# A change to a kernel

A Trainium2 kernel in raw Bass. Each change is traced through the code before it is run; then its result is given, and at the end why.

## The inputs

From the reference program:

~~~python
D_MODEL = 1024
BATCH = 1
SEQ = 256
DEPTH = 2
HEAD_DIM = 64
N_MIX_HEADS = 12
SWA_KV_HEADS = 3
SWA_WINDOW = 128
DIL_GROUPS = ((128, 1), (512, 4), (2048, 16))
DIL_HEADS = 4
MAX_DIL = 16
N_MEM = 256
MEM_HEADS = 4
BLOCK = 128
N_BUCKETS = 32
MAX_DISTANCE = 2048
D_FF = 3584
N_EXPERTS = 8
TOP_K = 2
EPS = 1e-5
NEG = -1e30
SWA_IN = N_MIX_HEADS * HEAD_DIM + 2 * SWA_KV_HEADS * HEAD_DIM + MEM_HEADS * HEAD_DIM
DIL_IN = len(DIL_GROUPS) * 3 * DIL_HEADS * HEAD_DIM + MEM_HEADS * HEAD_DIM
SWA_CAT = N_MIX_HEADS * HEAD_DIM + MEM_HEADS * HEAD_DIM
DIL_CAT = DIL_HEADS * HEAD_DIM + MEM_HEADS * HEAD_DIM
kernel_name = "hybrid_swa_sink_dilated_moe_trunk"
_drawn_inputs = setup_inputs
def setup_inputs(seed: int = 0) -> dict:
    key = jax.random.key(seed)
    ks = iter(jax.random.split(key, 32))
    f32 = jnp.float32
    n_even, n_odd = (DEPTH + 1) // 2, DEPTH // 2
    def nrm(shape, scale):
        return jax.random.normal(next(ks), shape, f32) * scale
    def gain(shape):
        return 1.0 + nrm(shape, 0.02)
    d = D_MODEL
    return {
        "x": nrm((BATCH, SEQ, d), 1.0),
        "mem": nrm((BATCH, N_MEM, d), 1.0),
        "rel_bias_table": nrm((N_BUCKETS, N_MIX_HEADS), 0.2),
        "mem_norm": gain((d,)),
        "norm_mix": gain((DEPTH, d)),
        "norm_ffn": gain((DEPTH, d)),
        "final_norm": gain((d,)),
        "swa_w_in": nrm((n_even, d, SWA_IN), d ** -0.5),
        "swa_sinks": nrm((n_even, N_MIX_HEADS), 0.5),
        "swa_w_mem_kv": nrm((n_even, d, 2 * MEM_HEADS * HEAD_DIM), d ** -0.5),
        "swa_w_out": nrm((n_even, SWA_CAT, d), SWA_CAT ** -0.5),
        "dil_w_in": nrm((n_odd, d, DIL_IN), d ** -0.5),
        "dil_w_mem_kv": nrm((n_odd, d, 2 * MEM_HEADS * HEAD_DIM), d ** -0.5),
        "dil_w_out": nrm((n_odd, DIL_CAT, d), DIL_CAT ** -0.5),
        "ffn_gate": nrm((n_even, d, D_FF), d ** -0.5),
        "ffn_up": nrm((n_even, d, D_FF), d ** -0.5),
        "ffn_down": nrm((n_even, D_FF, d), D_FF ** -0.5),
        "router": nrm((n_odd, d, N_EXPERTS), d ** -0.5),
        "moe_gate": nrm((n_odd, N_EXPERTS, d, D_FF), d ** -0.5),
        "moe_up": nrm((n_odd, N_EXPERTS, d, D_FF), d ** -0.5),
        "moe_down": nrm((n_odd, N_EXPERTS, D_FF, d), D_FF ** -0.5),
    }
def setup_inputs(seed=0):
    import zlib
    import numpy as np
    out = dict(_drawn_inputs(seed))
    spreads = {}
    factors = {'mem_norm': 6.672,
     'norm_mix': 5.164,
     'final_norm': 7.513,
     'swa_sinks': 6.37,
     'norm_ffn': 3.579}
    for name, (base, spread) in spreads.items():
        noise = np.random.default_rng([zlib.crc32(name.encode()), seed]).standard_normal(out[name].shape)
        drawn = base * np.exp(spread * noise) if base else spread * noise
        out[name] = __import__('jax').numpy.asarray(drawn.astype(out[name].dtype))
    for name, factor in factors.items():
        out[name] = (out[name] * factor).astype(out[name].dtype)
    return out
~~~

## The kernel

This version passes the check below. Parts that the changes do not touch are left out, as marked.

~~~python
from contextlib import ExitStack
import numpy as np
import concourse.bass as bass
from concourse import mybir
F32 = mybir.dt.float32
F32R = mybir.dt.float32r
I32 = mybir.dt.int32
ACT = mybir.ActivationFunctionType
ALU = mybir.AluOpType
AX = mybir.AxisListType
P = 128
D = 1024
SEQ = 256
TILES = SEQ // P
KT = D // P
DFF = 3584
FCH = 512
STEPS = DFF // FCH
FT = FCH // P
NE = 8
HD = 64
NH = 12
MH = 4
ITEMS = NH + MH
# ... lines 25 to 27 left out
RAW = 6
HIS = 4
LOS = 3
UNIT = 2048
SWA_IN = 1408
DIL_IN = 2560
HALF = P // 2
PAIRS = NE // 2
COLS = 2 * NE
RLEN = 3 * P
CHUNKS = (
    [("mk0", 512, 8, 0), ("mk1", 512, 8, 0)]
    + [("si", min(512, SWA_IN - o), 8, o) for o in range(0, SWA_IN, 512)]
    + [("so", 512, 8, o) for o in range(0, D, 512)]
    + [("di", 512, 8, o) for o in range(0, DIL_IN, 512)]
    + [("do", 512, 4, o) for o in range(0, D, 512)]
)
FFN_UNITS = STEPS * 6
PAIR_UNITS = 2 * FFN_UNITS
ROUNDS = PAIR_UNITS // RAW
def plan_units():
    first, n, ffn = [], 0, None
    for name, _, rows, _ in CHUNKS:
        if name == "di" and ffn is None:
            ffn, n = n, n + FFN_UNITS
        first.append(n)
        n += rows // 4
# ... lines 55 to 60 stand in the diff
TR0 = [sum(TR_BANKS[:i]) for i in range(len(TR_BANKS) + 1)]
T_MEM, T_MIX0, T_CAT0, T_FFN0, T_MIX1, T_CAT1, T_ROUTE = range(7)
# ... lines 63 to 89 left out
        layer, g = (0, 0) if n == 0 else (1, n - 1)
# ... lines 91 to 98 left out
    e, _, cols = w.shape
# ... lines 100 to 112 left out
def free(ap, *dims):
    return bass.AP(ap.tensor, ap.offset, [list(ap.ap[0])] + [list(d) for d in dims])
def trunk(nc, x, mem, rel_bias_table, mem_norm, norm_mix, norm_ffn, final_norm, swa_w_in, swa_sinks,
# ... lines 116 to 127 left out
    with ctx:
        def sb(name, shape, dt=F32, scope=ctx):
            return scope.enter_context(nc.sbuf_tensor(name, shape, dt))
        def sem(name):
            return ctx.enter_context(nc.semaphore(name))
        raw = sb("raw", [P, RAW, UNIT])
        whi = sb("whi", [P, HIS, UNIT], F32R)
        wlo = sb("wlo", [P, LOS, UNIT], F32R)
        h = sb("h", [P, TILES, D])
# ... lines 137 to 146 stand in the diff
        yhi_b = sb("yhi_b", [P, D], F32R)
# ... lines 148 to 150 left out
        ident, anti, before, ones, iota1 = (mats[:, i * P:(i + 1) * P] for i in range(5))
# ... lines 152 to 157 left out
        with ExitStack() as mix:
            proj = sb("proj", [P, TILES, DIL_IN], scope=mix)
            bias = sb("bias", [P, NH, SEQ], scope=mix)
            probs = sb("probs", [P, 3, 512], scope=mix)
            oraw = sb("oraw", [P, TILES, ITEMS, HD], scope=mix)
            sm = sb("sm", [P, 512], scope=mix)
        with ExitStack() as glu:
# ... lines 165 to 168 left out
            nhi = sb("nhi", [P, TILES, D], F32R, scope=glu)
            nlo = sb("nlo", [P, TILES, D], F32R, scope=glu)
# ... lines 171 to 177 stand in the diff
            low_sums = sb("low_sums", [P, FCH], F32R, scope=glu)
            rt = sb("rt", [P, 728], scope=glu)
            rw = sb("rw", [P, KT, NE], scope=glu)
            pos = sb("pos", [P, TILES, COLS], scope=glu)
# ... lines 182 to 191 left out
        ps = ctx.enter_context(nc.psum_tensor("ps", [P, 8, 512], F32))
# ... lines 193 to 200 left out
        raw_full = [sem(f"raw_full{i}") for i in range(RAW)]
        hi_ready, lo_ready, units_done = sem("hi_ready"), sem("lo_ready"), sem("units_done")
        table_one, rows_mm, rows_sb, rows_out, bias_in = (
            sem("table_one"), sem("rows_mm"), sem("rows_sb"), sem("rows_out"), sem("bias_in"))
        sq_done, std_done, rstd_done, hn_done = sem("sq_done"), sem("std_done"), sem("rstd_done"), sem("hn_done")
        tr_done, xhi_ready, xlo_ready = sem("tr_done"), sem("xhi_ready"), sem("xlo_ready")
        chunk_done, ev_act, ev_dve, y0_done = sem("chunk_done"), sem("ev_act"), sem("ev_dve"), sem("y0_done")
        qkT_done, qk_ready, s_done, nmr_done, nm_ready = (
# ... lines 209 to 215 stand in the diff
        zero_set, ffn_added = sem("zero_set"), sem("ffn_added")
        xtf_ready, logit_done, top_in, top_exp, rank_in, rank_done, comb_ready, table_ready = (
# ... lines 218 to 225 stand in the diff
        silu_b, act_b, turned_b, thi_b, tlo_b = sem("silu_b"), sem("act_b"), sem("turned_b"), sem("thi_b"), sem("tlo_b")
        pairs_ready, y_half = sem("pairs_ready"), sem("y_half")
        yhi_ready, ylo_ready, sc_done, h_added = sem("yhi_ready"), sem("ylo_ready"), sem("sc_done"), sem("h_added")
        part_sq, part_ms = sem("part_sq"), sem("part_ms")
# ... lines 230 to 238 left out
        def kv(layer, i, t, col):
            src = proj[:, t, col:col + HD] if i < NH else memkv[:, layer, t, col:col + HD]
# ... lines 241 to 255 stand in the diff
        def token_banks(op, t):
            n = TR_BANKS[op] // TILES
            return [(t * n + i, i) for i in range(n)]
        def part(x3, half, t):
# ... lines 260 to 268 left out
        def small_t(part):
            return thi[:, :, P + HALF * part:P + HALF * (part + 1)]
        def small_turned():
# ... lines 272 to 279 stand in the diff
            col = 768 - CHUNKS[C_SI + 1][3]
            return dst, free(ps[:, 4 + 2 * ((C_SI + 1) % 2) + t, col:col + 1], (HD, 3), (0, 2), (1, HD))
# ... lines 282 to 393 left out
        def _(act):
# ... lines 395 to 402 left out
            def cut_upto(n):
                while nxt[0] < n:
                    cut(nxt[0], 0)
                    nxt[0] += 1
# ... lines 407 to 441 left out
            def chunk_out(c, dst):
                k = source_norm(c)
                cut_upto(FIRST[c] + CHUNKS[c][2] // 4 + 2)
                act.wait_ge(rstd_done, 2 * k + 1)
                act.wait_ge(chunk_done, c + 1)
                if c == C_SI + 1:
                    act.activation(*keys_twice(0), ACT.Copy, scale=rstd[:, 2 * k:2 * k + 1])
                act.activation(dst, ps[:, chunk_bank(c, 0), 0:CHUNKS[c][1]], ACT.Copy, scale=rstd[:, 2 * k:2 * k + 1])\
                    .then_inc(ev_act, 1)
            def attention(layer):
                base = ITEMS * layer
                for n in range(ITEMS + 1):
                    if n < ITEMS and n % 2 == 0:
                        pair = (base + n) // 2
# ... lines 456 to 461 stand in the diff
                        act.wait_ge(nm_ready, base + i + 1)
# ... lines 463 to 508 left out
            act.wait_ge(units_done, FIRST[C_SI])
            xT_hi(T_MIX0, 0)
            for layer in range(2):
                act.wait_ge(rows_mm, layer + 1)
                act.activation(rows[:, layer, :], ps[0:NH, 4 + layer, 0:RLEN], ACT.Copy, scale=8.0).then_inc(rows_sb, 1)
            chunk_out(1, memkv[:, 1, 0, :])
# ... lines 515 to 522 stand in the diff
                xT_hi(T_CAT0, t)
# ... lines 524 to 528 left out
            for t in range(TILES):
                act.wait_ge(ev_dve, DVE_EV[C_SO + 1] - 1 + t)
# ... lines 531 to 562 left out
            for t in range(TILES):
# ... lines 564 to 571 stand in the diff
            xT_hi(T_CAT1, 1)
            preload(ACT.Sqrt)
            def route_root(t):
                act.wait_ge(ev_dve, DVE_EV[-1] - 2 + 2 * t)
# ... lines 576 to 591 left out
            cut_upto(MOE0 + 3)
# ... lines 593 to 603 stand in the diff
                act.activation(gate[:, :], ps[:, B_GATE, 0:2], ACT.Copy).then_inc(put_now, 1)
            def y_hi(odd, b):
                dst = (yhi, yhi_b)[odd]
                act.activation(dst[:, b * 512:(b + 1) * 512], ps[:, B_Y[odd][b], :], ACT.Copy, scale=gate[:, odd:odd + 1])\
                    .then_inc(yhi_ready, 1)
            def large_silu(pair, s, unit):
                act.wait_ge(units_done, unit)
                act.activation(silu[:, 0, :], ps[:, B_GA, :], ACT.Silu).then_inc(silu_a, 1)
# ... lines 612 to 615 left out
            def low_sums_of(part, unit):
                act.wait_ge(units_done, unit)
                act.activation(low_sums[:, :], ps[:, (B_UB, B_GB)[part], :], ACT.Copy).then_inc(low_out, 1)
            def small_silu(pair, s):
                act.wait_ge(folded, STEPS * pair + s + 1)
                act.activation(silu[:, 1, :], ps[:, B_GB, :], ACT.Silu).then_inc(silu_b, 1)
# ... lines 622 to 633 stand in the diff
                    for b in range(2):
# ... lines 635 to 664 left out
                    small_silu(pair, s)
                cut(MOE0 + PAIR_UNITS - 2, r)
                if final:
# ... lines 668 to 677 stand in the diff
            with act.Fori(0, middle) as k:
# ... lines 679 to 681 left out
            act.wait_ge(units_done, pair_unit(middle + 1, PAIR_UNITS - 3))
# ... lines 683 to 700 left out
        def _(dve):
# ... lines 702 to 713 left out
            def cut_upto(n):
                while nxt[0] < n:
                    cut(nxt[0], 0)
                    nxt[0] += 1
# ... lines 718 to 722 left out
            def gained(k, t, src, signal, value):
                dve.wait_ge(signal, value)
                wait_gain(k)
                dve.tensor_tensor(hn[:, t, :], src[:, t, :], gain[:, k % 2, :], ALU.mult).then_inc(hn_done, 1)
# ... lines 727 to 729 left out
            def norm(k, t, src):
                root(k, t)
                dve.wait_ge(rstd_done, 2 * k + t + 1)
# ... lines 733 to 740 stand in the diff
            def mem_lo(half):
                dve.wait_ge(mem_gain_ready, 1)
                for t in range(TILES):
                    b = 2 * t + half
                    dve.wait_ge(xhi_ready, TILES * half + t + 1)
                    for j in range(4):
                        kt = 4 * half + j
                        cols = slice(t * P, (t + 1) * P)
# ... lines 749 to 752 left out
            def chunk_out(c, dst):
                k = source_norm(c)
                own = rstd[:, 2 * k + 1:2 * k + 2]
                cut_upto(FIRST[c] + CHUNKS[c][2] // 4 + 2)
                dve.wait_ge(rstd_done, 2 * k + 2)
                dve.wait_ge(units_done, FIRST[c] + CHUNKS[c][2] // 4)
                if c == C_SI + 1:
                    dve.tensor_scalar(*keys_twice(1), own, None, ALU.mult)
                dve.tensor_scalar(dst, ps[:, chunk_bank(c, 1), 0:CHUNKS[c][1]], own, None, ALU.mult).then_inc(ev_dve, 1)
# ... lines 762 to 772 left out
            def attention(layer, factors, weights):
                base = ITEMS * layer
                for n in range(1, ITEMS + 3):
                    i = n - 1
                    if i < ITEMS:
# ... lines 778 to 792 left out
                            last.then_inc(nmr_done, 1)
# ... lines 794 to 799 stand in the diff
# ... lines 800 to 802 left out
                    if n in (7, 11, 15):
                        g = (n - 7) // 4
                        dve.wait_ge(o_done, 4 * (4 * layer + g + 1))
                        dve.tensor_copy(oraw[:, :, 4 * g:4 * g + 4, :].rearrange("p q i d -> p q (i d)"),
# ... lines 807 to 813 stand in the diff
                dve.tensor_tensor(dst.rearrange("p (i d) -> p i d", i=MH),
                                  ps[:, 7, t * SEQ:(t + 1) * SEQ].rearrange("p (i d) -> p i d", i=MH),
                                  free(sm[:, 108 + 16 * t:109 + 16 * t], (1, MH), (0, HD)), ALU.mult)\
                    .then_inc(cat_done, 1)
# ... lines 818 to 892 left out
            cut_upto(6)
# ... lines 894 to 908 stand in the diff
            cut_upto(FFN0 + 1)
# ... lines 910 to 955 left out
            cut_upto(FIRST[C_DI] + 2)
# ... lines 957 to 965 stand in the diff
                o = oraw[:, t, :, :].rearrange("p i d -> p (i d)")
# ... lines 967 to 1023 left out
            link(dve.tensor_tensor(one3, free(count_rank[:, 0:1], (0, NE), (1, NE)),
                                   free(job_rank[:, 0:1], (1, NE), (0, NE)), ALU.is_equal))
# ... lines 1026 to 1034 stand in the diff
                link(dve.tensor_tensor(number, one3, free(expert_no[:, 0:1], (0, NE), (1, NE)), ALU.mult))
# ... lines 1036 to 1058 left out
            def build_pick(pair):
# ... lines 1060 to 1072 stand in the diff
                    dve.wait_ge(yhi_ready, 4 * pair + 2 * odd + 1 + b)
# ... lines 1074 to 1093 left out
            def small_tlo(pair, s):
                dve.wait_ge(thi_b, STEPS * pair + s + 1)
                dve.tensor_tensor(small_t(1), small_turned(), small_t(0).bitcast(F32), ALU.subtract).then_inc(tlo_b, 1)
            def experts(pair, first=False, final=False):
# ... lines 1098 to 1129 left out
                large_tlo(pair, STEPS - 1)
# ... lines 1131 to 1146 stand in the diff
            dve.wait_ge(pairs_ready, 1)
# ... lines 1148 to 1153 left out
            def add_half(b, t):
                cols = slice(b * 512, (b + 1) * 512)
# ... lines 1156 to 1167 left out
        def _(pe):
            def three(dst, ahi, alo, bhi, blo, start, stop):
                pe.matmul(dst, ahi, bhi, start=start, stop=False)
                pe.matmul(dst, ahi, blo, start=False, stop=False)
                return pe.matmul(dst, alo, bhi, start=False, stop=stop)
            def keep_warm(bank, n):
                for _ in range(n):
                    pe.matmul(ps[:, bank, 0:SEQ], ident, mats[:, 0:SEQ], start=True, stop=True)
# ... lines 1176 to 1181 stand in the diff
                        dst, src = ps[:, b, j * P:(j + 1) * P], rows_[:, t, kt * P:(kt + 1) * P]
# ... lines 1183 to 1187 left out
            def chunk(c, op=None, between=None, by_tile=False, at=0, by_unit=False):
                _, width, rows_, _ = CHUNKS[c]
                if c >= 2:
                    pe.wait_ge(ev_act, ACT_EV[c - 2])
                    pe.wait_ge(ev_dve, DVE_EV[c - 2])
                n_units = rows_ // 4
                if by_unit or op is None and not by_tile:
# ... lines 1195 to 1200 stand in the diff
                        pe.wait_ge(lo_ready, u + 1)
                    if by_unit:
# ... lines 1203 to 1208 stand in the diff
                        cols = slice(j * width, (j + 1) * width)
                        if u == 0 and j < 3:
                            pe.wait_ge(first_lo, j + 1)
                        elif u == 0:
                            pe.wait_ge(lo_ready, 1)
                        last = three(dst, xhi[:, kt, t * P:(t + 1) * P], xlo[:, kt, t * P:(t + 1) * P],
                                     whi[:, u % HIS, cols], wlo[:, u % LOS, cols], kt == 0, kt == 4 * n_units - 1)
                    if t == TILES - 1:
                        last.then_inc(units_done, 1)
                    elif i == n_units - 1:
# ... lines 1219 to 1227 stand in the diff
                        for t in range(TILES):
                            pe.transpose(ps[:, 0, t * P:(t + 1) * P], proj[:, t, q:q + 2 * HD], anti)
                        for t in range(TILES):
                            if layer == 0 and n < NH:
                                keys = proj[:, t, K2 + n // 4 * 2 * HD:K2 + (n // 4 + 1) * 2 * HD]
                            else:
                                keys = proj[:, t, k:k + 2 * HD] if n < NH else memkv[:, layer, t, k:k + 2 * HD]
# ... lines 1235 to 1241 stand in the diff
                        pe.wait_ge(qk_ready, pair + 1)
                        if 2 <= i <= NH:
# ... lines 1244 to 1249 stand in the diff
                            for k in range(2):
                                half = slice(k * HD, (k + 1) * HD)
                                dst = ps[:, score_bank(i + k), qb * w0:qb * w0 + nk]
                                last = pe.matmul(dst, qk[half, pair % 2, qb * P:(qb + 1) * P],
                                                 qk[half, pair % 2, SEQ:SEQ + nk], start=True, stop=True)
# ... lines 1255 to 1261 stand in the diff
                        wait(pe, pT_ready, base + i - 1)
# ... lines 1263 to 1289 left out
            def unit_in(c, rounds, tiles, bank, half, first_tile_done=None):
                pe.wait_ge(lo_ready, c + RAW * rounds + 1)
                for t in range(tiles):
                    last = in_tile(c, rounds, t, bank, half)
                    if first_tile_done is not None and t == 0:
                        last.then_inc(first_tile_done, 1)
                last.then_inc(units_done, 1)
# ... lines 1297 to 1344 left out
            pe.wait_ge(ev_act, ACT_EV[0])
            pe.wait_ge(ev_dve, DVE_EV[0])
# ... lines 1347 to 1350 left out
            chunk(C_SI, T_MIX0)
# ... lines 1352 to 1365 stand in the diff
            for t in range(TILES):
                for i in range(2):
                    pe.wait_ge(lo_ready, FFN0 + i + 1)
                    pe.wait_ge(xlo_ready, TR0[T_FFN0] + 2 * t + i + 1)
                    last = in_tile(FFN0 + i, 0, t, B_U, i)
                    if t == 1:
                        last.then_inc(units_done, 1)
# ... lines 1373 to 1389 left out
            for t in range(TILES):
                pe.wait_ge(tlo_ready, EV_MOE - 1 + t)
                for i in range(2):
# ... lines 1393 to 1395 left out
                    if t == 1:
                        last.then_inc(units_done, 1)
# ... lines 1398 to 1400 left out
                        norm_transposed(3, T_MIX1, 0)
# ... lines 1402 to 1410 stand in the diff
            keep_warm(2, 3)
            pe.wait_ge(ev_act, ACT_EV[C_DO - 1])
            pe.wait_ge(ev_dve, DVE_EV[C_DO - 1])
            for t in range(TILES):
                for c in (C_DO, C_DO + 1):
                    u = FIRST[c]
                    pe.wait_ge(lo_ready, u + 1)
                    pe.wait_ge(xlo_ready, TR0[T_CAT1] + t + 1)
                    for kt in range(4):
                        cols = slice(kt * 512, (kt + 1) * 512)
# ... lines 1421 to 1442 left out
            pe.matmul(ps[:, B_RANK, NE:2 * NE], ones, sel[0], start=True, stop=False)
# ... lines 1444 to 1468 stand in the diff
                src = ((yhi, ylo), (yhi_b, ylo_b))[odd][lo]
# ... lines 1470 to 1483 left out
            def scatter_last(pair):
# ... lines 1485 to 1490 left out
                for b in range(2):
                    pe.wait_ge(yhi_ready, 4 * pair + 3 + b)
# ... lines 1493 to 1504 stand in the diff
                        last = pe.matmul(ps[0:HALF, bank, :], own, lo, start=False, stop=False)
# ... lines 1506 to 1508 left out
                last.then_inc(units_done, 1)
            def small_products(c, half, j, b, stop, begin=False):
                ft = 2 * half + j
                cols = slice(j * D + b * 512, j * D + b * 512 + 512)
# ... lines 1513 to 1540 left out
            def small_turn(pair, s):
                pe.wait_ge(act_b, STEPS * pair + s + 1)
                for j in range(FT):
                    last = pe.transpose(ps[:, B_GB, j * P:(j + 1) * P], act_h[:, 1, j * P:(j + 1) * P], ident)
                last.then_inc(turned_b, 1)
# ... lines 1546 to 1550 left out
            def large_out(c, rounds, half, final=False, begin=False):
                unit_out(c, rounds, [(thi[:, :, 0:P], tlo[:, :, 0:P])], half, final, begin)
# ... lines 1553 to 1562 stand in the diff
                    small_in(MOE0 + 4 + i, r, B_UB, i)
# ... lines 1564 to 1570 left out
                fold(pair, 0, 1)
# ... lines 1572 to 1584 stand in the diff
                        small_in(c + 6 + i, rs, B_GB, i)
                    if begin:
                        pe.wait_ge(put_now, 2 * pair + 2)
# ... lines 1588 to 1591 left out
                    for i in range(2):
                        small_out(c + 10 + i, rs, i, begin=begin)
# ... lines 1594 to 1619 stand in the diff
            with pe.Fori(0, middle) as k:
# ... lines 1621 to 1644 left out
~~~

## The check

Each version is built for the chip and then run in the instruction-level simulator with its race detector on. The run must end, and the outputs must be finite and agree with the reference within bounds. A version can fail by a data race, a semaphore race, a deadlock, NaN or inf, wrong values, a read of memory that it has not written, or a refusal by the build. The simulator fills memory that was never written with NaN and refuses most reads of bytes that still belong to an earlier tile.

## Change 1, to the kernel above

~~~diff
--- before.py
+++ after.py
@@ -55,6 +55,7 @@
     return first, ffn, n
 FIRST, FFN0, MOE0 = plan_units()
 C_SI, C_SO, C_DI, C_DO = 2, 5, 7, 12
+LAST_IN = (C_SO - 1, C_DO - 1)
 ACT_EV = [sum(CHUNKS[i][0] not in ("so", "do") for i in range(c + 1)) for c in range(len(CHUNKS))]
 DVE_EV = [sum(2 if CHUNKS[i][0] in ("so", "do") else 1 for i in range(c + 1)) for c in range(len(CHUNKS))]
 TR_BANKS = [4, 4, 4, 4, 4, 2, 4]
@@ -137,10 +138,11 @@
         hn = sb("hn", [P, TILES, D])
         with ExitStack() as attending:
             qk = sb("qk", [P, 2, 512], scope=attending)
-        xhi = sb("xhi", [P, KT, SEQ], F32R)
         with ExitStack() as attending:
+            sb("under_xhi", [P, KT, SEQ], scope=attending)
             probsT = sb("probsT", [P, 2, 512], scope=attending)
-        xlo = sb("xlo", [P, KT, SEQ], F32R)
+        xx = sb("xx", [P, 2, KT, SEQ], F32R)
+        xhi, xlo = xx[:, 0, :, :], xx[:, 1, :, :]
         gain = sb("gain", [P, 2, D])
         with ExitStack() as until_routing:
             memkv = sb("memkv", [P, 2, TILES, 512], scope=until_routing)
@@ -171,7 +173,6 @@
             yhi = sb("yhi", [P, D], F32R, scope=glu)
             ylo = sb("ylo", [P, D], F32R, scope=glu)
             zero = sb("zero", [P, 512], F32R, scope=glu)
-            pick = sb("pick", [P, TILES, 2, P], F32R, scope=glu)
             put = sb("put", [P, 2, SEQ], F32R, scope=glu)
             gate = sb("gate", [P, 2], scope=glu)
             lower = sb("lower", [P, HALF], F32R, scope=glu)
@@ -209,7 +210,8 @@
             sem("qkT_done"), sem("qk_ready"), sem("s_done"), sem("nmr_done"), sem("nm_ready"))
         p_ready, pT_done, pT_ready, o_done, o_out = (
             sem("p_ready"), sem("pT_done"), sem("pT_ready"), sem("o_done"), sem("o_out"))
-        fexp_in, fexp_out, cat_done = sem("fexp_in"), sem("fexp_out"), sem("cat_done")
+        fexp_in, fexp_out, cat_done, heads_mixed = (
+            sem("fexp_in"), sem("fexp_out"), sem("cat_done"), sem("heads_mixed"))
         dve_chain = sem("dve_chain")
         g_done, silu_ready, act_ready, t_done, thi_ready, tlo_ready = (
             sem("g_done"), sem("silu_ready"), sem("act_ready"), sem("t_done"), sem("thi_ready"), sem("tlo_ready"))
@@ -218,8 +220,8 @@
             sem("xtf_ready"), sem("logit_done"), sem("top_in"), sem("top_exp"), sem("rank_in"), sem("rank_done"),
             sem("comb_ready"), sem("table_ready"))
         nhi_ready, nlo_ready = sem("nhi_ready"), sem("nlo_ready")
-        pick_ready, gx_done, put_done, gxhi, gxlo, put_now = (
-            sem("pick_ready"), sem("gx_done"), sem("put_done"), sem("gxhi"), sem("gxlo"), sem("put_now"))
+        pick_ready, gx_done, put_done, gx_out, put_now = (
+            sem("pick_ready"), sem("gx_done"), sem("put_done"), sem("gx_out"), sem("put_now"))
         silu_a, act_a, turned_a, thi_a, tlo_a = (
             sem("silu_a"), sem("act_a"), sem("turned_a"), sem("thi_a"), sem("tlo_a"))
         lower_set, low_out, folded = sem("lower_set"), sem("low_out"), sem("folded")
@@ -241,15 +243,18 @@
             return src
         B_U, B_G, B_Y = (0, 1), (2, 3), ((4, 5), (6, 7))
         B_UA, B_GA, B_UB, B_GB = 0, 2, 1, 3
-        B_X, B_PUT, B_GATE, B_SC, B_SC_LAST = (0, 1, 2, 3), 4, 5, (4, 5, 6, 7), (0, 1, 2, 3)
+        B_X, B_X_FIRST = (0, 1, 2, 3, 0, 1, 2, 3), (0, 1, 2, 3, 4, 5, 6, 7)
+        B_PUT, B_GATE, B_SC, B_SC_LAST = 4, 5, (4, 5, 6, 7), (0, 1, 2, 3)
         B_LG, B_RANK = (4, 6), 5
         def score_bank(i):
-            return 3 + i % 3
+            return (3, 5, 4)[i % 3]
         def normed(k, t):
             return 2 * (k - 1) + t + 1
         def source_norm(c):
             return 0 if c < C_SI else 1 if c < C_SO else 3
         def chunk_bank(c, t):
+            if c in LAST_IN and t == 1:
+                return 7
             return 4 + 2 * t + (c - C_DI) % 2 if C_DI <= c < C_DO else 4 + 2 * (c % 2) + t
         def uses(c, rounds):
             return c // RAW + 1 + rounds
@@ -272,8 +277,13 @@
             return ps[:, B_GB, :].rearrange("p (k t) -> p k t", k=FT)[:, :, 0:HALF]
         def pair_unit(pair, i):
             return MOE0 + PAIR_UNITS * pair + i + 1
-        def two(bank):
-            return ps[:, bank, :].rearrange("p (k t) -> p k t", k=2)
+        GX = 2 * P + 2 * HALF
+        gathered = free(xx[:, 0, 0, 0:1], (GX, KT), (1, GX))
+        LARGE_HI, LARGE_LO = slice(0, P), slice(P + 2 * HALF, GX)
+        SMALL_HI, SMALL_BOTH = slice(P, P + HALF), slice(P, P + 2 * HALF)
+        pick = free(xx[:, 1, KT // 2, 0:1], (P + 3 * HALF, TILES), (1, P + 3 * HALF))
+        def picks_of(t, odd):
+            return pick[:, t, HALF:HALF + P] if odd == 0 else pick[:, t, HALF + P:3 * HALF + P]
         K2 = SWA_IN
         def keys_twice(t):
             dst = free(proj[:, t, K2:K2 + 1], (2 * HD, 3), (HD, 2), (1, HD))
@@ -456,6 +466,9 @@
                         act.wait_ge(qkT_done, pair + 1)
                         wait(act, s_done, base + n - 2)
                         act.activation(qk[:, pair % 2, :], ps[:, 0, :], ACT.Copy).then_inc(qk_ready, 1)
+                    if n == 0:
+                        c = LAST_IN[layer]
+                        chunk_out(c, proj[:, 0, CHUNKS[c][3]:CHUNKS[c][3] + CHUNKS[c][1]])
                     if n >= 1:
                         i = n - 1
                         bank = score_bank(i)
@@ -515,8 +528,9 @@
             xT_hi(T_MIX0, 1)
             chunk_out(C_SI, proj[:, 0, 0:CHUNKS[C_SI][1]])
             preload(ACT.Exp)
-            for c in range(C_SI + 1, C_SO):
+            for c in range(C_SI + 1, LAST_IN[0]):
                 chunk_out(c, proj[:, 0, CHUNKS[c][3]:CHUNKS[c][3] + CHUNKS[c][1]])
+            cut_upto(FIRST[LAST_IN[0]] + 4)
             act.wait_ge(rows_out, 32)
             attention(0)
             for t in range(TILES):
@@ -564,8 +578,9 @@
                 act.wait_ge(ffn_added, 2 * t + 2)
                 norm_root(3, t, h)
             preload(ACT.Exp)
-            for c in range(C_DI, C_DO):
+            for c in range(C_DI, LAST_IN[1]):
                 chunk_out(c, proj[:, 0, CHUNKS[c][3]:CHUNKS[c][3] + CHUNKS[c][1]])
+            cut_upto(FIRST[LAST_IN[1]] + 4)
             attention(1)
             xT_hi(T_CAT1, 0)
             cut_upto(MOE0 + 1)
@@ -593,11 +608,10 @@
             act.wait_ge(top_in, 1)
             act.activation(rt[:, 160:176], rt[:, 160:176], ACT.Exp).then_inc(top_exp, 1)
             preload(ACT.Silu)
-            def gather_hi(pair):
-                for b in range(4):
-                    act.wait_ge(gx_done, 4 * pair + b + 1)
-                    act.activation(xhi[:, 2 * b:2 * b + 2, 0:P + HALF], two(B_X[b])[:, :, 0:P + HALF], ACT.Copy)\
-                        .then_inc(gxhi, 1)
+            def gather_out(pair, n, banks=B_X):
+                act.wait_ge(gx_done, 4 * pair + n + 1)
+                b = banks[2 * n]
+                act.activation(gathered[:, 2 * n:2 * n + 2, :], ps[:, b:b + 2, 0:GX], ACT.Copy).then_inc(gx_out, 1)
             def put_out(pair):
                 act.wait_ge(put_done, pair + 1)
                 act.activation(put[:, :, :].rearrange("p o t -> p (o t)"), ps[:, B_PUT, :], ACT.Copy).then_inc(put_now, 1)
@@ -622,12 +636,16 @@
             def small_thi(pair, s):
                 act.wait_ge(turned_b, STEPS * pair + s + 1)
                 act.activation(small_t(0), small_turned(), ACT.Copy).then_inc(thi_b, 1)
+            def next_rows(pair):
+                for n in range(1, 3):
+                    gather_out(pair + 1, n)
+                act.wait_ge(units_done, pair_unit(pair, PAIR_UNITS - 3))
+                for b in range(2):
+                    y_hi(0, b)
+                gather_out(pair + 1, 3)
             def experts(pair, first=False, final=False):
                 r = ROUNDS * pair
                 if not first:
-                    act.wait_ge(units_done, pair_unit(pair - 1, PAIR_UNITS - 3))
-                    for b in range(2):
-                        y_hi(0, b)
                     cut(MOE0 + 1, r)
                     cut(MOE0 + 2, r)
                     act.wait_ge(units_done, pair_unit(pair - 1, PAIR_UNITS - 1))
@@ -668,10 +686,12 @@
                     small_thi(pair, STEPS - 1)
                 cut(MOE0 + PAIR_UNITS - 1, r)
                 if not final:
+                    small_thi(pair, STEPS - 1)
+                    gather_out(pair + 1, 0)
                     cut(MOE0 + PAIR_UNITS, r)
-                    small_thi(pair, STEPS - 1)
-                    gather_hi(pair + 1)
-            gather_hi(0)
+                    next_rows(pair)
+            for n in range(4):
+                gather_out(0, n, B_X_FIRST)
             experts(0, first=True)
             act.wait_ge(pairs_ready, 1)
             middle = act.value_load(jobs_i[0:1, 0:1], min_val=PAIRS - 2, max_val=2 * PAIRS - 2)
@@ -733,8 +753,10 @@
                 wait_gain(k)
                 dve.scalar_tensor_tensor(hn[:, t, :], src[:, t, :], rstd[:, 2 * k + t:2 * k + t + 1],
                                          gain[:, k % 2, :], ALU.mult, ALU.mult).then_inc(hn_done, 1)
-            def xT_lo(op, t):
+            def xT_lo(op, t, halves=(0, 1)):
                 for b, half in token_banks(op, t):
+                    if half not in halves:
+                        continue
                     dve.wait_ge(xhi_ready, TR0[op] + b + 1)
                     dve.tensor_tensor(part(xlo, half, t), four(b), part(xhi, half, t).bitcast(F32), ALU.subtract)\
                         .then_inc(xlo_ready, 1)
@@ -794,6 +816,9 @@
                         dve.wait_ge(nmr_done, 2 * (base + i + 1))
                         dve.tensor_scalar(free(sm[:, 32 + i:33 + i], (16, 2)), free(sm[:, i:i + 1], (16, 2)), -0.125,
                                           None, ALU.mult).then_inc(nm_ready, 1)
+                    if n == 2:
+                        c = LAST_IN[layer]
+                        chunk_out(c, proj[:, 1, CHUNKS[c][3]:CHUNKS[c][3] + CHUNKS[c][1]])
                     i = n - 3
                     if 0 <= i < ITEMS:
                         dve.wait_ge(pT_done, base + i + 1)
@@ -807,7 +832,9 @@
                                         ps[:, 6 + g % 2, :].rearrange("p (q c) -> p q c", q=2)).then_inc(o_out, 1)
                     if n == NH + 1:
                         factors()
-                weights()
+                    if n == ITEMS + 1:
+                        weights()
+            def memory_weights():
                 link(dve.reciprocal(wts[:, :, NH:], den[:, :, NH:]))
             def memory_out(layer, t, dst):
                 dve.wait_ge(o_done, 4 * (4 * layer + 4))
@@ -894,15 +921,23 @@
             xT_lo(T_MIX0, 0)
             chunk_out(1, memkv[:, 1, 1, :])
             xT_lo(T_MIX0, 1)
-            for c in range(C_SI, C_SO):
+            for c in range(C_SI, LAST_IN[0]):
                 chunk_out(c, proj[:, 1, CHUNKS[c][3]:CHUNKS[c][3] + CHUNKS[c][1]])
+            cut_upto(FIRST[LAST_IN[0]] + 4)
             attention(0, factors0, weights0)
-            for t in range(TILES):
-                dve.tensor_tensor(hn[:, t, 0:NH * HD].rearrange("p (i d) -> p i d", i=NH), oraw[:, t, 0:NH, :],
-                                  free(sm[:, 96 + 16 * t:97 + 16 * t], (1, NH), (0, HD)), ALU.mult)
-                memory_out(0, t, hn[:, t, NH * HD:])
-            for t in range(TILES):
-                xT_lo(T_CAT0, t)
+            def heads_out(t, a, b):
+                return dve.tensor_tensor(hn[:, t, a * HD:b * HD].rearrange("p (i d) -> p i d", i=b - a), oraw[:, t, a:b, :],
+                                         free(sm[:, 96 + 16 * t + a:97 + 16 * t + a], (1, b - a), (0, HD)), ALU.mult)
+            heads_out(0, 0, 8).then_inc(heads_mixed, 1)
+            heads_out(0, 8, NH)
+            memory_weights()
+            memory_out(0, 0, hn[:, 0, NH * HD:])
+            heads_out(1, 0, 8).then_inc(heads_mixed, 1)
+            xT_lo(T_CAT0, 0, (0,))
+            heads_out(1, 8, NH)
+            memory_out(0, 1, hn[:, 1, NH * HD:])
+            xT_lo(T_CAT0, 0, (1,))
+            xT_lo(T_CAT0, 1)
             cut_upto(FIRST[C_SO + 1] + 2)
             for t in range(TILES):
                 chunk_add(C_SO, t)
@@ -957,9 +992,11 @@
             xT_lo(T_MIX1, 1)
             for t in range(TILES):
                 root(3, t)
-            for c in range(C_DI, C_DO):
+            for c in range(C_DI, LAST_IN[1]):
                 chunk_out(c, proj[:, 1, CHUNKS[c][3]:CHUNKS[c][3] + CHUNKS[c][1]])
+            cut_upto(FIRST[LAST_IN[1]] + 4)
             attention(1, factors1, weights1)
+            memory_weights()
             for t in range(TILES):
                 link(dve.tensor_tensor(oraw[:, t, 0:NH, :], oraw[:, t, 0:NH, :],
                                        free(sm[:, 96 + 16 * t:97 + 16 * t], (1, NH), (0, HD)), ALU.mult))
@@ -1026,9 +1063,10 @@
             link(dve.tensor_tensor(place, twice, free(rt[:, 368:369], (NE, 2), (0, NE), (1, NE)), ALU.mult))
             link(dve.tensor_reduce(pos[:, :, 0:NE], place, AX.X, ALU.add))
             def make_pick(t, col):
-                dve.tensor_scalar(pick[:, t, 0, :], iota1, pos[:, t, col(0)], None, ALU.is_equal).then_inc(pick_ready, 1)
-                dve.tensor_scalar(pick[:, t, 1, :].rearrange("p (r s) -> p r s", r=2), free(iota1[:, 0:1], (0, 2), (1, HALF)),
+                dve.tensor_scalar(pick[:, t, 0:HALF], iota1[:, 0:HALF], pos[:, t, col(1)], None, ALU.is_equal)
+                dve.tensor_scalar(picks_of(t, 1).rearrange("p (r s) -> p r s", r=2), free(iota1[:, 0:1], (0, 2), (1, HALF)),
                                   pos[:, t, col(1)], None, ALU.is_equal).then_inc(pick_ready, 1)
+                dve.tensor_scalar(picks_of(t, 0), iota1, pos[:, t, col(0)], None, ALU.is_equal).then_inc(pick_ready, 1)
             for t in range(TILES):
                 make_pick(t, lambda odd: slice(odd, odd + 1))
             def expert_numbers():
@@ -1060,13 +1098,6 @@
                 dve.wait_ge(put_done, pair)
                 for t in range(TILES):
                     make_pick(t, lambda odd: bass.ds(2 * pair + odd, 1))
-            def gather_lo(pair):
-                for b in range(4):
-                    dve.wait_ge(gxhi, 4 * pair + b + 1)
-                    k = slice(2 * b, 2 * b + 2)
-                    dve.tensor_tensor(xlo[:, k, 0:P], two(B_X[b])[:, :, 0:P], xhi[:, k, 0:P].bitcast(F32), ALU.subtract)
-                    dve.tensor_tensor(xhi[:, k, P + HALF:2 * P], two(B_X[b])[:, :, P + HALF:2 * P],
-                                      xhi[:, k, P:P + HALF].bitcast(F32), ALU.subtract).then_inc(gxlo, 1)
             def y_lo(pair, odd):
                 hi, lo = ((yhi, ylo), (yhi_b, ylo_b))[odd]
                 for b in range(2):
@@ -1131,16 +1162,11 @@
                 cut(MOE0 + PAIR_UNITS - 3, r)
                 small_mul(pair, STEPS - 1)
                 cut(MOE0 + PAIR_UNITS - 2, r)
-                if final:
-                    small_tlo(pair, STEPS - 1)
+                small_tlo(pair, STEPS - 1)
                 cut(MOE0 + PAIR_UNITS - 1, r)
                 if not final:
                     cut(MOE0 + PAIR_UNITS, r)
-                    small_tlo(pair, STEPS - 1)
-                    gather_lo(pair + 1)
             expert_numbers()
-            cut_upto(MOE0 + 2)
-            gather_lo(0)
             cut_upto(MOE0 + 3)
             combine_gates()
             experts(0, first=True)
@@ -1176,6 +1202,12 @@
             def transpose_x(op, t):
                 turned = op in (T_CAT0, T_CAT1)
                 for b, half in token_banks(op, t):
+                    if op == T_CAT0 and half == 0:
+                        pe.wait_ge(heads_mixed, t + 1)
+                    elif op == T_CAT0:
+                        if t == 0:
+                            keep_warm(4, 2)
+                        pe.wait_ge(cat_done, t + 1)
                     for j in range(4):
                         kt = 4 * half + j
                         rows_ = memx if op == T_MEM else hn
@@ -1195,6 +1227,8 @@
                     order = [(i, t) for i in range(n_units) for t in range(TILES)]
                 else:
                     order = [(i, t) for t in range(TILES) for i in range(n_units)]
+                if c in LAST_IN:
+                    order = order[:-1]
                 for step, (i, t) in enumerate(order):
                     u = FIRST[c] + i
                     if u > 0:
@@ -1203,6 +1237,8 @@
                         pe.wait_ge(xlo_ready, TR0[op] + step + 1)
                     elif op is not None:
                         pe.wait_ge(xlo_ready, TR0[op] + t * n_units + i + 1)
+                    if c in LAST_IN and (i, t) == (0, 1):
+                        pe.wait_ge(ev_dve, DVE_EV[c - 1])
                     dst = ps[:, chunk_bank(c, t), 0:width]
                     for j in range(4):
                         kt = 4 * i + j
@@ -1219,9 +1255,20 @@
                         last.then_inc(chunk_done, 1)
                     if step == at and between is not None:
                         between()
+            def rest_of_chunk(c, first, end):
+                width, u = CHUNKS[c][1], FIRST[c] + 1
+                for j in range(first, end):
+                    cols = slice(j * width, (j + 1) * width)
+                    last = three(ps[:, chunk_bank(c, 1), 0:width], xhi[:, 4 + j, P:2 * P], xlo[:, 4 + j, P:2 * P],
+                                 whi[:, u % HIS, cols], wlo[:, u % LOS, cols], False, j == 3)
+                if end == 4:
+                    last.then_inc(units_done, 1)
             def attention(layer):
                 base = ITEMS * layer
                 for n in range(ITEMS + 4):
+                    if n == 8:
+                        pe.wait_ge(ev_act, ACT_EV[LAST_IN[layer]])
+                        pe.wait_ge(ev_dve, DVE_EV[LAST_IN[layer]])
                     if n < ITEMS and n % 2 == 0:
                         q, k, _ = items[layer][n]
                         wait(pe, qk_ready, (base + n) // 2)
@@ -1235,7 +1282,7 @@
                             last = pe.transpose(ps[:, 0, SEQ + t * P:SEQ + (t + 1) * P], keys, ident)
                         last.then_inc(qkT_done, 1)
                     if n == 0:
-                        keep_warm(1, 2)
+                        rest_of_chunk(LAST_IN[layer], 0, 2)
                     i = n - 1
                     if 0 <= i < ITEMS and i % 2 == 0:
                         pair = (base + i) // 2
@@ -1244,6 +1291,8 @@
                             pe.wait_ge(nm_ready, base + i - 1)
                         elif i > NH:
                             pe.wait_ge(p_ready, 2 * (base + i - 1))
+                        if i == 2:
+                            pe.wait_ge(ev_act, ACT_EV[LAST_IN[layer]])
                         w0 = P if i < NH else SEQ
                         for qb in range(TILES):
                             nk = w0 if qb == 0 else SEQ
@@ -1255,7 +1304,7 @@
                                 if qb == TILES - 1:
                                     last.then_inc(s_done, 1)
                         if i == 0:
-                            keep_warm(1, 3)
+                            rest_of_chunk(LAST_IN[layer], 2, 4)
                     i = n - 3
                     if 0 <= i < ITEMS:
                         pe.wait_ge(p_ready, 2 * (base + i + 1))
@@ -1352,14 +1401,13 @@
             for c in range(C_SI + 1, C_SO):
                 chunk(c)
             pe.wait_ge(const_in, 16)
-            keep_warm(1, 2)
-            pe.wait_ge(ev_act, ACT_EV[C_SO - 1])
-            pe.wait_ge(ev_dve, DVE_EV[C_SO - 1])
+            pe.wait_ge(ev_act, ACT_EV[C_SO - 2])
+            pe.wait_ge(ev_dve, DVE_EV[C_SO - 2])
             attention(0)
             def mixed_transposed(layer, op, t):
-                pe.wait_ge(cat_done, 2 * layer + t + 1)
+                if layer == 1:
+                    pe.wait_ge(cat_done, 2 + t + 1)
                 transpose_x(op, t)
-            keep_warm(4, 3)
             mixed_transposed(0, T_CAT0, 0)
             chunk(C_SO, T_CAT0, lambda: mixed_transposed(0, T_CAT0, 1))
             chunk(C_SO + 1, None, lambda: norm_transposed(2, T_FFN0, 0), True, 2)
@@ -1402,9 +1450,8 @@
             chunk(C_DI, T_MIX1, lambda: norm_transposed(3, T_MIX1, 1))
             for c in range(C_DI + 1, C_DO):
                 chunk(c)
-            keep_warm(1, 2)
-            pe.wait_ge(ev_act, ACT_EV[C_DO - 1])
-            pe.wait_ge(ev_dve, DVE_EV[C_DO - 1])
+            pe.wait_ge(ev_act, ACT_EV[C_DO - 2])
+            pe.wait_ge(ev_dve, DVE_EV[C_DO - 2])
             attention(1)
             keep_warm(2, 2)
             mixed_transposed(1, T_CAT1, 0)
@@ -1444,25 +1491,25 @@
             pe.matmul(ps[:, B_RANK, NE:2 * NE], before, sel[1], start=False, stop=True).then_inc(rank_done, 1)
             pe.matmul(ps[:, B_RANK + 2, 0:NE], ones, sel[0], start=True, stop=False)
             pe.matmul(ps[:, B_RANK + 2, 0:NE], ones, sel[1], start=False, stop=True).then_inc(rank_done, 1)
-            def gather(pair, first=False):
+            def gather(pair, kts, banks=B_X):
                 pe.wait_ge(pick_ready, 4 * pair + 4)
-                for kt in range(KT):
-                    dst = ps[:, B_X[kt // 2], kt % 2 * SEQ:(kt % 2 + 1) * SEQ]
-                    for n, (t, part) in enumerate([(t, part) for t in range(TILES) for part in (nhi, nlo)]):
-                        last = pe.matmul(dst, part[:, t, kt * P:(kt + 1) * P], pick[:, t, :, :], start=n == 0, stop=n == 3)
+                for kt in kts:
+                    for part, picks, dst in ((nhi, slice(HALF, 2 * P), slice(0, GX // 2)),
+                                             (nlo, slice(0, GX // 2), slice(GX // 2, GX))):
+                        for t in range(TILES):
+                            last = pe.matmul(ps[:, banks[kt], dst], part[:, t, kt * P:(kt + 1) * P], pick[:, t, picks],
+                                             start=t == 0, stop=t == 1)
                     if kt % 2 == 1:
                         last.then_inc(gx_done, 1)
-                    if kt == KT - 3 and not first:
-                        pe.wait_ge(tlo_b, STEPS * pair)
             def put_turned(pair):
                 for odd in range(2):
                     for t in range(TILES):
                         pe.transpose(ps[:, B_PUT, odd * SEQ + t * P:odd * SEQ + (t + 1) * P],
-                                     pick[:, t, odd, :].bitcast(F32), ident)
+                                     picks_of(t, odd).bitcast(F32), ident)
                 pe.wait_ge(comb_ready, 1)
                 for odd in range(2):
                     for t in range(TILES):
-                        last = pe.matmul(ps[:, B_GATE, odd:odd + 1], pick[:, t, odd, :].bitcast(F32),
+                        last = pe.matmul(ps[:, B_GATE, odd:odd + 1], picks_of(t, odd).bitcast(F32),
                                          comb[:, t, bass.ds(2 * pair + odd, 1)], start=t == 0, stop=t == 1)
                 last.then_inc(put_done, 1)
             def place(odd, lo, b, bank, start, stop):
@@ -1493,12 +1540,20 @@
                     place(1, 0, b, B_SC_LAST, False, False)
                     pe.wait_ge(ylo_ready, 4 * pair + 3 + b)
                     place(1, 1, b, B_SC_LAST, False, True)
+            def large_in(c, rounds, bank, half):
+                pe.wait_ge(lo_ready, c + RAW * rounds + 1)
+                for j in range(4):
+                    kt = 4 * half + j
+                    cols = slice(j * FCH, (j + 1) * FCH)
+                    last = three(ps[:, bank, :], gathered[:, kt, LARGE_HI], gathered[:, kt, LARGE_LO], whi[:, c % HIS, cols],
+                                 wlo[:, c % LOS, cols], kt == 0, kt == KT - 1)
+                last.then_inc(units_done, 1)
             def small_in(c, rounds, bank, half):
                 pe.wait_ge(lo_ready, c + RAW * rounds + 1)
                 for j in range(4):
                     kt = 4 * half + j
                     cols = slice(j * FCH, (j + 1) * FCH)
-                    both, own = xhi[:, kt, P:2 * P], xhi[:, kt, P:P + HALF]
+                    both, own = gathered[:, kt, SMALL_BOTH], gathered[:, kt, SMALL_HI]
                     hi, lo = whi[:, c % HIS, cols], wlo[:, c % LOS, cols]
                     if kt < KT - 1:
                         pe.matmul(ps[:, bank, :], both, hi, start=kt == 0, stop=False)
@@ -1553,10 +1608,10 @@
             def experts(pair, first=False, final=False):
                 r = ROUNDS * pair
                 for i in range(2):
-                    pe.wait_ge(gxlo, 4 * pair + 2 * i + 2)
-                    unit_in(MOE0 + i, r, 1, (B_UA,), i)
+                    pe.wait_ge(gx_out, 4 * pair + (3 + i if not first else 2 + 2 * i))
+                    large_in(MOE0 + i, r, B_UA, i)
                 for i in range(2):
-                    unit_in(MOE0 + 2 + i, r, 1, (B_GA,), i)
+                    large_in(MOE0 + 2 + i, r, B_GA, i)
                 if not first:
                     scatter(pair - 1)
                 for i in range(2):
@@ -1572,13 +1627,13 @@
                 def step(s, begin=False):
                     c, rs = MOE0 - 4, r + 2 * s
                     for i in range(2):
-                        unit_in(c + i, rs, 1, (B_UA,), i)
+                        large_in(c + i, rs, B_UA, i)
                     small_turn(pair, s - 1)
                     for i in range(2):
                         small_in(c + 2 + i, rs, B_UB, i)
                     pe.wait_ge(tlo_a, STEPS * pair + s)
                     for i in range(2):
-                        unit_in(c + 4 + i, rs, 1, (B_GA,), i)
+                        large_in(c + 4 + i, rs, B_GA, i)
                     fold(pair, s, 0)
                     pe.wait_ge(tlo_b, STEPS * pair + s)
                     for i in range(2):
@@ -1594,26 +1649,28 @@
                 step(1, True)
                 with pe.Fori(2, STEPS) as s:
                     step(s)
+                if not final:
+                    gather(pair + 1, (0,))
                 pe.wait_ge(tlo_a, STEPS * pair + STEPS)
                 large_out(MOE0 + PAIR_UNITS - 4, r, 0, True)
-                if final:
-                    small_turn(pair, STEPS - 1)
+                small_turn(pair, STEPS - 1)
+                if not final:
+                    gather(pair + 1, (1, 2))
                 large_out(MOE0 + PAIR_UNITS - 3, r, 1, True)
-                if not final:
-                    small_turn(pair, STEPS - 1)
-                    gather(pair + 1)
                 pe.wait_ge(tlo_b, STEPS * pair + STEPS)
                 if final:
                     small_out_by_halves(MOE0 + PAIR_UNITS - 2, r)
                 else:
+                    gather(pair + 1, (3,))
                     for i in range(2):
+                        pe.wait_ge(gx_out, 4 * pair + 4 + i + 1)
+                        gather(pair + 1, (4 + 2 * i, 5 + 2 * i))
                         small_out(MOE0 + PAIR_UNITS - 2 + i, r, i, True)
             pe.wait_ge(nlo_ready, 2)
             pe.wait_ge(zero_set, 2)
             pe.wait_ge(lower_set, 1)
             keep_warm(6, 2)
-            gather(0, first=True)
-            keep_warm(6, 1)
+            gather(0, range(KT), B_X_FIRST)
             experts(0, first=True)
             pe.wait_ge(pairs_ready, 1)
             middle = pe.value_load(jobs_i[0:1, 0:1], min_val=PAIRS - 2, max_val=2 * PAIRS - 2)
~~~

### Trace

1. The hunks in order:
- `LAST_IN = (4, 11)` is added.
- `xhi` and `xlo` become halves of one tile `xx`, with `under_xhi` as placeholder below `probsT`.
- `pick` loses its own tile; `heads_mixed` and `gx_out` arrive; `gxhi` and `gxlo` go.
- `B_X`, `score_bank` and `chunk_bank` change; `gathered` and `pick` become views of `xx`.
- ACT: the last input chunk's evacuation moves into attention; `gather_out` and `next_rows` appear.
- DVE: same chunk move, `weights()` moves to n 17, `heads_out` is split, `gather_lo` goes, `small_tlo` moves up.
- PE: the last quarter of a chunk runs inside attention, `transpose_x` waits per half, and the gather is split over the expert tail.

2. Layout of `xx`, in fp32 elements per partition. `xhi` is 0..2047 and `xlo` 2048..4095. `qk` (1024) lies under `xhi` kt 0..3. `under_xhi` holds 2048, so `probsT` (1024) lies under `xlo` kt 0..3. `gathered` has 8 rows of GX = 384, so 0..3071. `pick` starts at 2048+1024 = 3072 and takes 2*320 = 640, ending at 3712. The views are disjoint and in bounds. Space shrinks by the removed `pick`.

3. Does `rest_of_chunk` read bytes that `qk` or `probsT` overwrite? It reads `xhi[:, 4 + j, P:2 * P]` and the same of `xlo`: kt 4..7, beyond both. The dropped step is `order[:-1]`; without `op` the order is (0,0),(0,1),(1,0),(1,1), so exactly unit 1, t 1 is dropped. The kt 0..3 reads end before PE's transposes, whose `qkT_done` ACT awaits before writing `qk`. Closed by that wait.

4. Banks of the delayed chunk. c=4 uses bank 4 (t 0) and 7 (t 1); c=3 had 6 and 7, c=2 had 4 and 5. Bank 7 is guarded by `pe.wait_ge(ev_dve, DVE_EV[c - 1])` at (0,1). For c=11, t 0 is bank 4; c=10 held 5 and 7, guarded alike. Scores of items 0 and 1 use banks 3 and 5; bank 5 was released by the `C_SO - 2` and `C_DO - 2` waits. Item 2 uses bank 4, after `if i == 2: pe.wait_ge(ev_act, ACT_EV[LAST_IN[layer]])`. Outputs of group 0 use bank 6, whose chunk users (c=3 t 0, c=9 t 1) are inside those waits. Group 1 uses bank 7; with an offset of four trips, item 4 comes at n=8, where PE first waits for both evacuations.

5. Could the accumulation in bank 7 lose its bits? Parts run with start False and write bank 7; the transposes and scores between go to 0, 3 and 5. The Trainium skill's PSUM page says a first matmul clears only its own bank, so the partial sum survives.

6. Are proj columns read before they exist? In layer 0, c=4 covers 1024..1407: values of kv heads 1 and 2 and memory queries. Item 4 is the first with head 1, at n=8 behind the wait. In layer 1, c=11 covers 2048..2559; in the input's natural order that is group 2's values and the memory queries, items 8 and up. The item table is left out; nothing printed contradicts that order.

7. Deadlock in that move? DVE at n=2 needs `units_done` from `rest_of_chunk(…, 2, 4)`, issued at PE n=1 after scores that need only `qk_ready` 1 in layer 0 and 9 in layer 1. ACT at n=0 needs `chunk_done`, already given. The cuts reach FIRST+3, whose low slot is FIRST's, released at (0,1). No cycle.

8. `weights()` at n=17 comes after factors (n=13) and after `pT_done` of item 14, so exps of items 0..11 are done. `memory_weights` runs after n=18, where item 15's `pT_done` implies its sum. The bodies of `weights0` and `weights1` are left out.

9. `T_CAT0`: half 0 is columns 0..511, heads 0..7, matching `heads_out(t, 0, 8)` and `heads_mixed`. Half 1 waits `cat_done`, raised after `heads_out(t, 8, NH)` in DVE order. DVE gives cat 1 and heads 2 before its first `xT_lo`, and that needs only heads 1, so no cycle. `chunk(C_SO)` writes bank 7 for t 1 after `xlo_ready` +3, which follows `memory_out(0, 1)`, the last reader of bank 7. `keep_warm(4, 2)` hits bank 4, whose last score (item 14) was consumed through `p_ready`.

10. The gather's columns. Each `pick` row is small 0..63, large 64..191, small twice 192..319. nhi with 64..255 gives large hi at 0..127 and small hi at 128..191. nlo with 0..191 gives small lo at 192..255 and large lo at 256..383. `LARGE_LO` = 256..384 and `SMALL_BOTH` = 128..256 agree. The second group's start clears bits, not the finished first group's data. 384 fp32 fit one bank. Values are copied unchanged, since each pick column selects at most one row.

11. `make_pick` increments twice per t, so 4 per pair. It writes former `xlo` kt 4..6; those were last read by layer 1's input chunks, since `T_CAT1` has kt 0..3. `build_pick` waits `put_done`, after that pair's gathers and transposes on PE.

12. The tail of pair 0, units 80..83. gather kt 0 takes bank 0, the same position where a new step would write B_UA. After unit 80 and `small_turn` (which awaited `act_b`, freeing bank 1), kt 1 and 2 take banks 1 and 2; bank 2 was freed by `tlo_a`. After `tlo_b`, kt 3 takes bank 3. kt 4,5 wait `gx_out` 5, meaning n=0 of the next pair; kt 6,7 wait 6. ACT's copies over `gathered` follow `gx_done`, hence every earlier read by `large_in` and `small_in`. The next pair waits `gx_out` 4*1+3 = 7 (banks 0,1 drained, kt 0..5) and 8.

13. Could that tail lock? DVE `small_tlo` waits ACT `small_thi`, which follows hi cut 83 (needs unit 79) and PE's `small_turn`. That needs `small_mul`, after low cut 81 (needs unit 78). Low cut 83 needs unit 80, cut 84 unit 81, both before small_out. ACT's `gather_out` 1 follows hi cut 84, needing unit 80. `next_rows` waits for unit 81 and reads banks 4,5 while PE writes 6,7; `gather_out` 3 needs only unit 82 before it. The chain is acyclic. `yhi_ready` keeps its order.

14. First gather uses all eight banks: 4..7 held logits and ranks. Those reads feed pos, hence `pick_ready`, awaited by PE. Whether any later DVE line rereads banks 6 or 7 is left out. Experts(0) waits `gx_out` 2 and 4 before units 0 and 1.

15. Forecast: no fault found. The riskiest access is the chunk remainder in bank 7 beside attention, closed by the bank-7 wait at (0,1) and the n=8 waits. A pass is expected; residual doubt sits in the left-out lines on banks 4..7 and the weights bodies.

Verdict before the run: it passes the check (chance of passing: 77 in 100).

### Result

The version passed the check. It also gave the right result on a Trainium2 chip.

## Why change 1 passed

A near version failed with a data race:

~~~text
RaceCondition: Single-core race (core 0)
WRITE(xx) without proper synchronization with prior op WRITE(xx) which is DVE instruction #420, but this WRITE is only synchronized with DVE instructions through #419.
Prior Instruction I-2797 : DVE TensorScalarPtr wait:S[dve_chain]>=31 out=[dt.float32r@xx_set+3072:[[4096, 128], [192, 2], [1, 128]]] in=[dt.float32@mats_set+512:[[752, 128], [0, 2], [0, 2], [1, 64]], dt.float32@pos_set+1:[[32, 128], [1, 1]]] op0=AluOpType.is_equal reverse0=False op1=AluOpType.bypass reverse1=False apply_transpose=False is_tensor_scalar_addr=False is_scalar_tensor_tensor=False is_tensor_tensor_scan=False negate_second_output=False  update:S[pick_ready]++1
[cut]
~~~

From that version to this one (the hunks that bear on the fault; 5 others are left out):

~~~diff
--- before.py
+++ after.py
@@ -1065,7 +1064,7 @@
             link(dve.tensor_reduce(pos[:, :, 0:NE], place, AX.X, ALU.add))
             def make_pick(t, col):
-                dve.tensor_scalar(free(pick[:, t, 0:1], (HALF + P, 2), (HALF, 2), (1, HALF)),
-                                  free(iota1[:, 0:1], (0, 2), (0, 2), (1, HALF)), pos[:, t, col(1)], None,
-                                  ALU.is_equal).then_inc(pick_ready, 1)
+                dve.tensor_scalar(pick[:, t, 0:HALF], iota1[:, 0:HALF], pos[:, t, col(1)], None, ALU.is_equal)
+                dve.tensor_scalar(picks_of(t, 1).rearrange("p (r s) -> p r s", r=2), free(iota1[:, 0:1], (0, 2), (1, HALF)),
+                                  pos[:, t, col(1)], None, ALU.is_equal).then_inc(pick_ready, 1)
                 dve.tensor_scalar(picks_of(t, 0), iota1, pos[:, t, col(0)], None, ALU.is_equal).then_inc(pick_ready, 1)
             for t in range(TILES):
~~~

The easiest place to break is `make_pick`, which writes one 320-element row of `pick` per token tile with no wait between its instructions. Here the three writes are disjoint: `pick[:, t, 0:HALF]` covers 0..63, `picks_of(t, 1)` covers 192..319, and `picks_of(t, 0)` covers 64..191. They need no order among themselves. PE reads only after `pe.wait_ge(pick_ready, 4 * pair + 4)`, which counts two increments per tile.

The near version used one write with steps `(HALF + P, 2), (HALF, 2), (1, HALF)`. Its printed output, `[192, 2], [1, 128]` at offset 3072, covers 0..127 and 192..319. The following `picks_of(t, 0)` writes 64..191, so elements 64..127 were written twice by DVE with nothing between. The message reports a WRITE of `xx` against the prior WRITE I-2797, DVE instruction #420, synchronized only through #419. The second instruction is cut; in the printed code the next write of those bytes is `picks_of(0, 0)`, on the same engine.

The deciding rule comes from the message: two writes of the same bytes by DVE instructions need a wait or an explicit drain between them. The Trainium skill's VectorE page shows the automatic DRAIN after every DVE op leaves a same-engine read-after-write unsafe; it does not measure write-after-write. Splitting the write removes the overlap. The near version on a chip: not run.

The trace in hindsight. The forecast was right. Step 10 decides it only in part: its ranges, small 0..63, large 64..191, small twice 192..319, are correct and disjoint, but they were used for the gather's columns. No step asked whether the three DVE writes overlap. Step 15 called bank 7 the riskiest access instead.

Step 11 is loose in "after that pair's gathers and transposes"; read of the pair being built, it is false: `dve.wait_ge(put_done, pair)` is met after `pair` increments, so the previous pair's put has finished; that pair's own gather comes later, behind `pick_ready`.

Steps 6, 8, 11 and 14 rest partly on left-out lines: the item table, the weights bodies, later users of `xlo`, later reads of banks 4..7. The pass settles those doubts for the simulated run, and the chip's result was right too.

To carry over. When several DVE writes fill one row and are merged or split, list each write's element ranges from its steps and counts, and check that writes with no wait between them are disjoint.
